# A change to a kernel

A Trainium2 kernel in raw Bass. Each change is traced through the code before it is run; then its result is given, and at the end why.

## The inputs

From the reference program:

~~~python
D_MODEL = 1024
BATCH = 1
SEQ = 512
DEPTH = 2
CHUNK = 64
N_MIXERS = 2
EPS = 1e-6
RET_HEADS = 4
RET_QK_DIM = D_MODEL // RET_HEADS
RET_V_DIM = 2 * D_MODEL // RET_HEADS
RET_QK_WIDTH = RET_HEADS * RET_QK_DIM
RET_WIDTH = RET_HEADS * RET_V_DIM
ROPE_BASE = 10000.0
ATT_HEADS = 16
ATT_HEAD_DIM = 2 * D_MODEL // ATT_HEADS
ATT_WIDTH = ATT_HEADS * ATT_HEAD_DIM
LEFT_CHUNKS = 8
BAND = (LEFT_CHUNKS + 1) * CHUNK
MAX_REL = 2 * CHUNK
N_RET_LAYERS = (DEPTH + 1) // 2
N_ATT_LAYERS = DEPTH // 2
DEPTH_2 = 1
D_MIX = 1024
GDN_HEADS = 4
GDN_HEAD_DIM = 128
GDN_WIDTH = 512
GDN_CONV = 4
GDN_CHUNK = 64
DSA_HEADS = 4
DSA_HEAD_DIM = 64
DSA_WIDTH = 256
DSA_Q_RANK = 256
DSA_KV_RANK = 128
IDX_HEADS = 4
IDX_DIM = 64
DSA_TOPK_MAX = 256
Q_BLOCK = 128
CONV_CH = 256
CONV_WIDTH = 31
MEM_LEN = 256
XA_HEADS = 4
XA_HEAD_DIM = 128
XA_WIDTH = 512
D_FF = 4 * D_MODEL
N_IN = 3 * GDN_WIDTH + GDN_WIDTH + 2 * GDN_HEADS + DSA_Q_RANK + DSA_KV_RANK + IDX_DIM + IDX_HEADS + 2 * CONV_CH
def setup_inputs(seed=0):
    out = dict(first_inputs(seed))
    for name, value in second_inputs(seed + 1).items():
        if name != "x":
            out[name + "_2"] = value
    return out
def setup_inputs(seed=0):
    import zlib
    import numpy as np
    out = dict(_drawn_inputs(seed))
    spreads = {}
    factors = {'att_q_g': 6.611,
     'att_k_g': 7.118,
     'norm_mix_2': 3.734,
     'gdn_norm_2': 8.0,
     'dsa_q_norm_2': 8.0,
     'dsa_k_norm_2': 8.0,
     'conv_dw_b_2': 6.028,
     'conv_ln_g_2': 28.724,
     'conv_ln_b_2': 22.474,
     'norm_mem_2': 8.0,
     'norm_cross_2': 8.0,
     'xa_q_norm_2': 8.0,
     'xa_k_norm_2': 8.0,
     'norm_mlp_2': 12.751}
    for name, (base, spread) in spreads.items():
        noise = np.random.default_rng([zlib.crc32(name.encode()), seed]).standard_normal(out[name].shape)
        drawn = base * np.exp(spread * noise) if base else spread * noise
        out[name] = __import__('jax').numpy.asarray(drawn.astype(out[name].dtype))
    for name, factor in factors.items():
        out[name] = (out[name] * factor).astype(out[name].dtype)
    return out
~~~

## The kernel

This version passes the check below. Parts that the changes do not touch are left out, as marked.

~~~python
from contextlib import ExitStack
import numpy as np
import concourse.bass as bass
from concourse import mybir
ALU = mybir.AluOpType
ACT = mybir.ActivationFunctionType
AX = mybir.AxisListType
F32 = mybir.dt.float32
F32R = mybir.dt.float32r
I32 = mybir.dt.int32
P = 128
D = 1024
S = 512
KT = D // P
NT = S // P
# ... lines 16 to 20 left out
GH, GD = 4, 128
# ... lines 22 to 24 left out
MEM = 256
# ... lines 26 to 28 left out
RING = 4
# ... lines 30 to 68 left out
    def done(self, name=None):
        self.count += 1
        if name is not None:
            self.marks[name] = (self.count, self.loop)
        return self.sem, 1
# ... lines 74 to 80 left out
    def at(self, name, i=None):
        value, loop = self.known.get(name, (1, None))
        if loop is None:
            return self.sem, value
        per, start, first = self.known["loop " + loop]
        return self.sem, (i - first) * per + value
# ... lines 87 to 95 left out
def build(nc, ins, out, known):
    ctx = ExitStack()
    with ctx:
        def sb(name, shape, dt=F32, where=ctx):
            return where.enter_context(nc.sbuf_tensor(name, shape, dt))
        def sem(name):
            return ctx.enter_context(nc.semaphore(name))
# ... lines 103 to 114 left out
        xT = sb("xT", [P, KT, S])
# ... lines 116 to 120 left out
        goz = nc.alloc_sbuf_tensor_at("gdn_o_gated", [P, NT, GH, P], F32, offset=nc.sbuf_base - 2 * KT * S * 4)
# ... lines 122 to 124 left out
        wh = sb("wh", [P, RING, KT, P], F32R)
        wl = sb("wl", [P, RING, KT, P], F32R)
        ident = const[:, 0:P]
# ... lines 128 to 133 left out
        acc = [ctx.enter_context(nc.psum_tensor(f"acc{b}", [P, S], F32)) for b in range(2)]
        sc = [ctx.enter_context(nc.psum_tensor(f"sc{b}", [P, S], F32)) for b in range(2)]
        ob = [ctx.enter_context(nc.psum_tensor(f"ob{b}", [P, S], F32)) for b in range(2)]
        st = ctx.enter_context(nc.psum_tensor("st", [P, S], F32))
        bc = ctx.enter_context(nc.psum_tensor("bc", [P, S], F32))
        raw_full = [sem(f"raw_full{s}") for s in range(RING)]
        high_done = sem("high_done")
        split_done = sem("split_done")
        unit_used = sem("unit_used")
# ... lines 143 to 145 left out
        decay_in, bias_in, mem_in = sem("decay_in"), [sem("bias_in0"), sem("bias_in1")], sem("mem_in")
# ... lines 147 to 151 left out
        PE = Steps(sem("tensor_steps"), known.get("PE", {}))
        AC = Steps(sem("scalar_steps"), known.get("AC", {}))
        V = Steps(sem("vector_steps"), known.get("V", {}))
# ... lines 155 to 159 left out
        def at(name, shape, offset, dt=F32):
            size = 4
            for n in shape[1:]:
                size *= n
            assert offset + size <= REGION, (name, offset + size)
            return nc.alloc_sbuf_tensor_at(name, shape, dt, offset=region + offset)
# ... lines 166 to 170 left out
        ADA_PART = [(1, 0), (1, 4), (0, 0), (0, 4)]
# ... lines 172 to 199 left out
        Mh = at("Mh", [P, KT, S], 0, F32R)
        Ml = at("Ml", [P, KT, S], 16 * KB, F32R)
# ... lines 202 to 245 left out
        m_tok = at("mem_tok", [P, 2, D], 32 * KB)
        mT = at("mem_t", [P, KT, MEM], 40 * KB)
# ... lines 248 to 269 left out
        MIX_COLUMN = {"gate": 2764, "u": 2508, "cq": 2056, "ckv": 2312, "q": 0, "k": 512, "v": 1024, "z": 1536}
# ... lines 271 to 287 left out
        U = {}
# ... lines 289 to 293 left out
        def rows(w, k0, k1, c0, n=P):
            return w[k0 * P:k1 * P, bass.ds(c0, n)].rearrange("(k p) n -> p k n", p=P)
        def product(e, bank, u, c, rhs_high, rhs_low, start=True, stop=True, k1=KT, inputs=None, late=None, hook=None):
            s = c % RING
            e.wait_ge(split_done, u + 1)
            for k in range(k1):
                if inputs is not None:
                    e.wait_ge(*V.at(f"{inputs}h{k}"))
                if late is not None and late[0] == k:
                    e.wait_ge(*late[1])
                e.matmul(bank[:, :], wh[:, s, k, :], rhs_high(k), start=(start and k == 0), stop=False)
                e.matmul(bank[:, :], wh[:, s, k, :], rhs_low(k), start=False, stop=False)
                last = e.matmul(bank[:, :], wl[:, s, k, :], rhs_high(k), start=False,
                                stop=(stop and k == k1 - 1))
                if k == k1 - 1:
                    last.then_inc(unit_used, 1)
                if hook is not None:
                    hook(k)
        def feat(e, bank, u, c, inputs=None):
            product(e, bank, u, c, lambda k: hh[:, k, :], lambda k: hl[:, k, :], inputs=inputs)
        def pair(e, u, c, inputs=None, free=None, high=None, low=None, hooks={}):
# ... lines 315 to 318 left out
            for n, (b, k) in enumerate(order):
                s = (c + b) % RING
                if n in hooks:
                    hooks[n]()
                if k == 0:
                    e.wait_ge(split_done, u + b + 1)
# ... lines 325 to 328 left out
                e.matmul(acc[b][:, :], wh[:, s, k, :], high[:, k, :], start=(k == 0), stop=False)
                e.matmul(acc[b][:, :], wh[:, s, k, :], low[:, k, :], start=False, stop=False)
                last = e.matmul(acc[b][:, :], wl[:, s, k, :], high[:, k, :], start=False, stop=(k == KT - 1))
                if k == KT - 1:
                    last.then_inc(unit_used, 1)
        def tok(e, u, c, tag, free, lh=hh, ll=hl, tiles=NT, between=None, banks=acc):
            s = c % RING
            assert s % 2 == 0
            e.wait_ge(split_done, u + 2)
            for t in range(tiles):
# ... lines 339 to 341 left out
                for k in range(KT):
                    h, l = lh[:, k, t * P:(t + 1) * P], ll[:, k, t * P:(t + 1) * P]
                    e.matmul(o, h, wh[:, s:s + 2, k, :], start=(k == 0), stop=False)
                    e.matmul(o, h, wl[:, s:s + 2, k, :], start=False, stop=False)
                    last = e.matmul(o, l, wh[:, s:s + 2, k, :], start=False, stop=(k == KT - 1))
                if t == tiles - 1:
                    last.then_inc(unit_used, 2)
# ... lines 349 to 352 left out
        def columns(e, x, c0, start, stop, name=None, n=NT, parts=P, of=None):
            for t in range(n):
                last = e.matmul(st[:, c0 + t:c0 + t + 1], x[:, t * P:(t + 1) * P],
# ... lines 356 to 360 left out
        def turned_squares(e, x, bank, name):
            for t in range(NT):
                last = e.transpose(bank[:, t * P:(t + 1) * P], x[:, t * P:(t + 1) * P], ident)
            last.then_inc(*PE.done(name))
        def step(e, ins, steps, name=None):
            ins.then_inc(*steps.done(name))
            e.wait_ge(*steps.last())
        def rsqrt(e, n, scale, name=None, c0=0):
            step(e, e.tensor_scalar(rs[:, 1, 0:n], st[:, c0:c0 + n], scale, EPS, ALU.mult, ALU.add), V)
# ... lines 370 to 380 left out
        def spread(e, name, n=NT, c0=0, bank=None):
            for t in range(n):
                last = e.transpose((bc if bank is None else bank)[:, t * P:(t + 1) * P],
                                   rs[:, 0, c0 + t:c0 + t + 1].to_broadcast([P, P]), ident)
            last.then_inc(*PE.done(name))
        def squares(e, tag, ready, xin=None, n=S):
            for k in range(KT):
# ... lines 388 to 390 left out
                e.activation(sq[:, k % 2, 0:n], (xT if xin is None else xin)[:, k, :], ACT.Square)\
# ... lines 392 to 400 left out
        def norm_spread(e, tag, nt=NT):
            e.wait_ge(*V.at(f"{tag}root"))
            spread(e, f"{tag}bc", nt)
# ... lines 404 to 406 left out
        def norm_vector(e, tag, g, bias=None, xin=None, normed=None, hhi=None, hlo=None, n=S):
            xin, normed, hhi, hlo = (xT, hn, hh, hl) if xin is None else (xin, normed, hhi, hlo)
# ... lines 409 to 433 left out
        def out_squares(e, tag, turns, tiles, before=None):
            with e.Fori(0, turns) as i:
# ... lines 436 to 438 left out
                for b in range(tiles):
                    e.wait_ge(*V.at(f"{tag}x{b}", i))
                    e.activation(sq[:, b % 2, :].unsqueeze(1), xT[:, bass.ds(i * tiles + b, 1), :], ACT.Square)\
                     .then_inc(*AC.done(f"{tag}sq{b}"))
                AC.leave(turns)
        def add_squares(e, tag, b, i):
            e.wait_ge(*AC.at(f"{tag}sq{b}", i))
            e.wait_ge(*V.last())
            e.tensor_tensor(dg[:, :], dg[:, :], sq[:, b % 2, :], ALU.add).then_inc(*V.done(f"{tag}ss{b}"))
        def flat_high(e, tag, name, j, g):
            e.wait_ge(*V.at(f"{name}x{j}"))
# ... lines 450 to 456 stand in the diff
                                   op0=ALU.mult, op1=ALU.subtract).then_inc(*V.done(f"{tag}h{j}"))
        def out_tensor(e, tag, free, ready, gaps=None, between=None):
            c = U[tag]
            def turn(i):
                for half in range(2):
                    for b in range(2):
                        if half == 0:
# ... lines 464 to 466 left out
                        product(e, ob[b], c + i * 4 + 2 * half + b, c + 2 * half + b,
# ... lines 468 to 479 left out
        def out_vector(e, tag, gate, between=None, sums=True):
# ... lines 481 to 483 left out
            with e.Fori(0, KT // 2) as i:
                V.enter(tag, i)
                for b in range(2):
                    x = xT[:, bass.ds(i * 2 + b, 1), :]
                    p = acc[b][:, :].unsqueeze(1)
                    e.wait_ge(unit_used, c + i * 4 + b + 3)
# ... lines 490 to 513 left out
        def _(e):
            def load(u, c, turn, src, k1=KT, n=P, col=0, k0=0):
                s = c % RING
                if c >= RING or not isinstance(turn, int):
                    e.wait_ge(split_done, u - RING + 1)
                e.dma_start(raw[:, s, k0:k1, col:col + n], src).then_inc(raw_full[s], 16)
            for t in range(NT):
                e.dma_start(x_tok[:, t, :], ins["x"][0, t * P:(t + 1) * P, :]).then_inc(x_in[t], 16)
            def load_ada0(n):
                part, k0 = ADA_PART[n]
                for j in range(KT // 2):
                    e.dma_start(ada_w0[n][:, 2 * j:2 * j + 2, :],
                                rows(ins["ada_w"][0], 2 * j, 2 * j + 2, part * D + k0 * P, S)).then_inc(ada_in[n][j], 16)
            load_ada0(0)
            load_ada0(1)
            w = ins["ret_w_in"][0]
# ... lines 530 to 543 left out
            for k in range(KT):
                e.dma_start(ada_g0[:, k, :], ins["ada_w"][0, k * P:(k + 1) * P, 2 * D:3 * D]).then_inc(gate_in[k], 16)
# ... lines 546 to 548 left out
            def load_out(name, w, r0=0):
                with e.Fori(0, KT // 2) as i:
                    for j in range(4):
                        c = U[name] + j
                        k0 = r0 + 8 * (j // 2)
                        load(c + i * 4, c, i, rows(w, k0, k0 + 8, (i * 2 + j % 2) * P))
            load_out("ret_out", ins["ret_w_out"][0])
            w1 = ins["att_w_in"][0]
# ... lines 557 to 560 left out
            load_out("att_out", ins["att_w_out"][0])
            wm = ins["w_in_2"][0]
            for p, (name, j) in enumerate(MIX):
                u = U["mix"] + p
                if name == "small":
                    load(u, u, 0, rows(ins["w_small"], 0, KT, 0))
                else:
                    c0 = MIX_COLUMN[name] + j * P
                    load(u, u, 0, wm[:, c0:c0 + P].rearrange("(k p) n -> p k n", p=P))
            def load_flat(name, w, k1, turns):
                with e.Fori(0, turns) as i:
                    for j in range(4):
                        c = U[name] + j
                        load(c + i * 4, c, i, rows(w, 0, k1, (i * 4 + j) * P), k1=k1)
            load_flat("mix_out", ins["w_out_2"][0], KT, 2)
            load_flat("xa_k", ins["xa_wkv_2"][0], KT, 1)
            load_flat("xa_q", ins["xa_wq_2"][0], KT, 1)
            load_flat("xa_v", ins["xa_wkv_2"][0][:, XH * XD:], KT, 1)
            load_flat("xa_out", ins["xa_wo_2"][0], 4, 2)
            for half in range(2):
                w = ins["mlp_w1_2"][0][:, half * 2048:(half + 1) * 2048]
                load_flat(f"mlp_in{half}", w, KT, 4)
                load_out(f"mlp_out{half}", ins["mlp_w2_2"][0], 16 * half)
            PARTS = [(0, 2), (2, 4), (4, 6), (6, 7), (7, 8)]
            for k0, k1 in PARTS:
                e.wait_ge(*AC.at(f"outc{k1 - 1}"))
                e.dma_start(out.rearrange("b (t p) d -> p (b t) d", p=P)[:, :, k0 * P:k1 * P],
                            x_tok[:, :, k0 * P:k1 * P]).then_inc(out_done, 16)
            e.wait_ge(out_done, 16 * len(PARTS))
        @block.gpsimd
        def _(e):
            def split(s, turn, k1=KT):
                u = turn * RING + s
                e.wait_ge(raw_full[s], turn * 16 + 16)
                if not isinstance(turn, int):
                    e.wait_ge(unit_used, u - RING + 1)
                    e.sem_inc(slot_free, 1)
                e.tensor_scalar(wh[:, s, 0:k1, :], raw[:, s, 0:k1, :], 1.0, 1.0, ALU.mult, ALU.mult).then_inc(high_done, 1)
                e.wait_ge(high_done, u + 1)
                for k0 in range(0, k1, KT // 2):
                    low = e.tensor_tensor(wl[:, s, k0:k0 + KT // 2, :], raw[:, s, k0:k0 + KT // 2, :],
                                          wh[:, s, k0:k0 + KT // 2, :].bitcast(F32), ALU.subtract)
                low.then_inc(split_done, 1)
# ... lines 604 to 611 left out
            def split_high(u):
                s = u % RING
                e.wait_ge(raw_full[s], u // RING * 16 + 16)
                e.wait_ge(unit_used, u - RING + 1)
                e.sem_inc(slot_free, 1)
                e.tensor_scalar(wh[:, s, :, :], raw[:, s, :, :], 1.0, 1.0, ALU.mult, ALU.mult).then_inc(high_done, 1)
            def split_low(u, half):
                s, k0 = u % RING, half * KT // 2
# ... lines 620 to 622 left out
                if half:
                    low.then_inc(split_done, 1)
# ... lines 625 to 651 left out
            e.wait_ge(unit_used, U["mix"] + len(MIX))
# ... lines 653 to 671 left out
        def _(e):
            count_from(e, AC)
            e.dma_start(small[:, :], ins["small"]).then_inc(small_in, 16)
            e.dma_start(const[:, :], ins["const"]).then_inc(const_in, 16)
            e.dma_start(pos[:, :], ins["positions"].to_broadcast([P, S])).then_inc(pos_in, 16)
# ... lines 677 to 691 left out
            e.dma_start(dec[:, :], ins["decay"][0]).then_inc(decay_in, 16)
            e.dma_start(glev[:, :, :], ins["levels"].rearrange("p (l n) -> p l n", l=LEVELS)).then_inc(levels_in, 16)
# ... lines 694 to 702 left out
            with e.Fori(0, RH) as i:
# ... lines 704 to 706 left out
                for j, dst in enumerate((q_[:, 0, :], q_[:, 1, :], k_[:, 0, :], k_[:, 1, :])):
                    e.wait_ge(unit_used, c + j + 1)
                    e.activation(dst, (acc + ob)[j][:, :], ACT.Copy).then_inc(*AC.done(f"r_qk{j}"))
                for n in range(2):
                    for b in range(2):
                        if b == 0:
                            e.wait_ge(*PE.at(f"r_v{n}", i))
                        else:
                            e.wait_ge(unit_used, c + 6 + 2 * n)
# ... lines 716 to 718 left out
                def gate(n):
                    e.wait_ge(unit_used, c + 9 + n)
# ... lines 721 to 741 left out
            def load_ada1(k):
                if k >= 2:
                    e.wait_ge(*V.at(f"ada1sum{k - 2}"))
                e.dma_start(ada_w1[:, k % 2, :], ins["ada_w"][1, k * P:(k + 1) * P, :]).then_inc(ada1_in[k % 2], 16)
            def ret_out_square(n):
# ... lines 747 to 749 left out
                e.activation(sq[:, n % 2, :], xT[:, n, :], ACT.Square).then_inc(*AC.done(f"ret_outsq{n}"))
# ... lines 751 to 767 left out
            def att_evict(i, t, j):
                c = U["att"] + i * 8
                dst = (aq, ak)[j // 2][:, j % 2, :]
                e.wait_ge(unit_used, c + j + 1)
# ... lines 772 to 792 left out
            def att_value(i, t, b):
                c = U["att"] + i * 8
                e.wait_ge(*(PE.at(f"{t}v", i) if b == 0 else (unit_used, c + 6)))
# ... lines 796 to 799 left out
            def att_gate(i, t, h):
                e.wait_ge(unit_used, U["att"] + i * 8 + 7 + h)
# ... lines 802 to 843 left out
            for n in range(KT):
# ... lines 845 to 847 left out
                e.activation(sq[:, n % 2, :], xT[:, n, :], ACT.Square).then_inc(*AC.done(f"att_outsq{n}"))
                e.activation(ph[:, n, :], xT[:, n, :], ACT.Copy, scale=sm("norm_mix", n, 1)).then_inc(*AC.done(f"nphi{n}"))
            e.dma_start(wqb[:, :, :], ins["dsa_w_qb_2"][0].rearrange("(k p) n -> p k n", p=P)).then_inc(dsa_w_in, 16)
            e.dma_start(wqi[:, :, :], ins["dsa_w_qi_2"][0].rearrange("(k p) n -> p k n", p=P)).then_inc(dsa_w_in, 16)
# ... lines 852 to 854 left out
            def mix_evict(p):
                name, j = MIX[p]
                x = acc[p % 2]
                e.wait_ge(*(V.at(f"nms{p}") if p < 2 else (unit_used, U["mix"] + p + 1)))
# ... lines 859 to 918 left out
            for p in range(len(MIX)):
# ... lines 920 to 922 left out
                if p == 1:
                    for k in range(3, KT):
                        mix_high(k)
                    for a, b in ((0, 0), (DD, 0), (2 * DD, DD)):
                        e.dma_start(wkvb[:, a:a + DD], ins["dsa_w_kvb_2"][0][:, b:b + DD]).then_inc(dsa_w_in, 16)
# ... lines 928 to 997 left out
            for j in range(2):
                e.wait_ge(*V.at(f"c_y{j}"))
                e.activation(Mh[:, 6 + j, :], co[:, j, :], ACT.Copy, scale=0.5).then_inc(*AC.done(f"c_hi{j}"))
# ... lines 1001 to 1023 left out
            def dsa_high(g):
                e.wait_ge(*PE.at(f"d_o{g}"))
                e.activation(Mh[:, 4 + g, :], bc[:, :], ACT.Copy).then_inc(*AC.done(f"d_hi{g}"))
            for n in range(SLOTS + 2):
# ... lines 1028 to 1032 left out
                if 1 <= n <= SLOTS:
# ... lines 1034 to 1036 left out
                    e.activation(gX[:, (n - 1) % 2, :, :], heads(sc[(n - 1) % 2]), ACT.Copy)\
# ... lines 1038 to 1058 left out
                    if t == 1:
                        e.wait_ge(*V.at("g_z3"))
                    e.activation(gwT[:, t, :, :], heads(ob[t % 2]), ACT.Copy, scale=-1.0).then_inc(*AC.done(f"g_wc{t}"))
            for t in range(NT):
                e.wait_ge(*PE.at(f"g_vn{t}"))
                e.activation(gvn[:, t % 2, :, :], heads(sc[t % 2]), ACT.Copy).then_inc(*AC.done(f"g_vnc{t}"))
                e.wait_ge(*PE.at(f"g_o{t}"))
                if t >= 2:
# ... lines 1067 to 1085 stand in the diff
            for j in range(KT):
                flat_high(e, "nx", "mix_out", j, "norm_cross")
                if j >= 2:
                    e.wait_ge(*V.at(f"mix_outss{j - 2}"))
                e.activation(sq[:, j % 2, :], xT[:, j, :], ACT.Square).then_inc(*AC.done(f"mix_outsq{j}"))
                if 1 <= j <= 4:
                    memory_out(2 * j - 2)
                    memory_out(2 * j - 1)
# ... lines 1094 to 1096 left out
            for h in range(XH):
                e.wait_ge(unit_used, U["xa_k"] + 1 + h)
                e.wait_ge(*(PE.at(f"x_cols{h + 2}") if h >= 2 else V.at(f"mix_outss{KT - 2 + h}")))
                e.activation(sq[:, h % 2, 0:MEM], ob[h % 2][:, 0:MEM], ACT.Square).then_inc(*AC.done(f"x_sq{h + 4}"))
                e.activation(xk[:, h, :], ob[h % 2][:, 0:MEM], ACT.Copy).then_inc(*AC.done(f"x_k{h}"))
            def cross_values(j):
                e.wait_ge(unit_used, U["xa_v"] + 2 + 2 * j)
                e.activation(xv[:, :, j * 256:(j + 1) * 256], acc[j][:, :].rearrange("p (t n) -> p t n", t=2),
                             ACT.Copy).then_inc(*AC.done(f"x_v{j}"))
            def cross_query(h):
                e.wait_ge(unit_used, U["xa_q"] + 1 + h)
# ... lines 1108 to 1124 left out
            for h in range(XH):
# ... lines 1126 to 1131 left out
                e.activation(Mh[:, h, :], ob[h % 2][:, :], ACT.Copy).then_inc(*AC.done(f"x_hi{h}"))
            for j in range(KT):
                flat_high(e, "nf", "xa_out", j, "norm_mlp")
                e.activation(fsq[:, j, :], xT[:, j, :], ACT.Square).then_inc(*AC.done(f"nfsq{j}"))
            for half in range(2):
                if half:
                    e.wait_ge(*PE.at("nfbc"))
                    e.activation(fscale[:, :], bc[:, :], ACT.Copy).then_inc(*AC.done("nfscale"))
                    e.wait_ge(unit_used, U["mlp_out0"] + 16)
                with e.Fori(0, 4) as i:
                    AC.enter(f"mlp{half}_scalar", i)
                    for j in range(4):
                        b = j % 2
                        e.wait_ge(unit_used, U[f"mlp_in{half}"] + j + 1 + i * 4)
# ... lines 1146 to 1156 left out
        def _(e):
            count_from(e, PE)
            e.wait_ge(const_in, 16)
            for t in range(NT):
                e.wait_ge(x_in[t], 16)
                for half in range(2):
                    if t >= 1:
                        e.wait_ge(*AC.at(f"x{2 * t + half - 2}"))
                    for k in range(4):
                        last = e.transpose(ob[half][:, k * P:(k + 1) * P],
                                           x_tok[:, t, (4 * half + k) * P:(4 * half + k + 1) * P], ident)
                    last.then_inc(*PE.done(f"x{2 * t + half}"))
            def ada_part(n):
                if n >= 2:
                    e.wait_ge(*V.at(f"mod0{n - 2}"))
                for k in range(KT):
                    if k % 2 == 0:
                        e.wait_ge(ada_in[n][k // 2], 16)
                    last = e.matmul(sc[n % 2][:, :], cond[:, 0, k:k + 1].to_broadcast([P, P]), ada_w0[n][:, k, :],
# ... lines 1176 to 1182 left out
            with e.Fori(0, RH) as i:
# ... lines 1184 to 1192 left out
                for n in range(NT):
                    if n >= 2:
                        e.wait_ge(*V.at(f"r_s{n - 2}", i))
                    for d in range(2):
                        last = e.matmul(sc[n % 2][:, 0:(NT - n) * P], k_[:, d, n * P:(n + 1) * P],
# ... lines 1198 to 1220 left out
                spread(e, "r_bc")
# ... lines 1222 to 1255 left out
            def att_scores(i, t, h, n):
# ... lines 1257 to 1263 left out
                e.matmul(sc[n % 2][:, 0:(n + 1) * P], aq[:, h, n * P:(n + 1) * P], ak[:, h, 0:(n + 1) * P],
                         start=True, stop=True).then_inc(*PE.done(f"{t}sc{h}{n}"))
# ... lines 1266 to 1320 left out
            def att_vg(i, t):
# ... lines 1322 to 1331 left out
                e.wait_ge(*V.at(f"{t}k0", i))
# ... lines 1333 to 1495 left out
            for p in range(len(MIX)):
# ... lines 1497 to 1537 left out
                if p == 21:
                    e.wait_ge(*V.at("g_roots"))
                    spread(e, "c_bc", c0=32)
# ... lines 1541 to 1562 left out
            def dsa_transposes(g, h, part):
# ... lines 1564 to 1566 left out
                else:
                    e.wait_ge(*(V.at("d_lo0") if g else AC.at("g_vb3")))
                a = 0
                for n in range(*TURNED[part]):
                    for m in range(n, NT):
                        last = e.transpose(bc[:, a:a + P], dS[:, h, QOFF[m] + n * P:QOFF[m] + (n + 1) * P], ident)
# ... lines 1573 to 1581 left out
            def inverse_back(n):
                e.wait_ge(*(V.at(f"g_TT{n - 4}") if n >= 4 else G.at(f"g_TT0{n}")))
                e.wait_ge(*(AC.at(f"g_Tc{n - 2}") if n >= 2 else V.at(f"g_QKT{n + 2}")))
                for h in range(GH):
                    last = e.transpose(ob[n % 2][:, h * P:(h + 1) * P], gTT[:, n % NT, h, :], ident)
                last.then_inc(*PE.done(f"g_T{n}"))
            def inverse_left(n):
# ... lines 1589 to 1591 left out
                for h in range(GH):
                    last = e.matmul(sc[n % 2][:, h * P:(h + 1) * P], gMT[:, n % 2, h, :], gT[:, n % 2, h, :],
# ... lines 1594 to 1621 left out
            def scan_values(t):
# ... lines 1623 to 1627 left out
                for h in range(GH):
                    last = e.matmul(sc[t % 2][:, h * P:(h + 1) * P], gTT[:, t, h, :], gvtok[:, t, h, :],
# ... lines 1630 to 1632 left out
            def scan_correction(t):
                e.wait_ge(*V.at(f"g_S{t - 1}"))
                e.wait_ge(*AC.at(f"g_wc{t}"))
                for h in range(GH):
                    last = e.matmul(sc[t % 2][:, h * P:(h + 1) * P], gwT[:, t, h, :], gst[(t - 1) % 2][:, h, :],
# ... lines 1638 to 1664 left out
                    o = ob[t % 2][:, h * P:(h + 1) * P]
                    last = e.matmul(o, gvn[:, t % 2, h, :], gQKT[:, t, h, :], start=True, stop=(t == 0))
                    if t:
                        last = e.matmul(o, gst[(t - 1) % 2][:, h, :], gqkv[:, h, t * P:(t + 1) * P], start=False, stop=True)
                last.then_inc(*PE.done(f"g_o{t}"))
            def scan_squares(t):
                e.wait_ge(*AC.at(f"g_osq{t}"))
                for h in range(GH):
# ... lines 1673 to 1684 stand in the diff
                if t + 2 < NT:
                    scan_values(t + 2)
                if t:
# ... lines 1688 to 1722 stand in the diff
                if k == 0:
                    e.wait_ge(mem_in, 16)
# ... lines 1725 to 1731 stand in the diff
                    memory_turned(2 * j)
                    memory_turned(2 * j + 1)
                if j == 3:
                    norm_spread(e, "nk", 2)
# ... lines 1736 to 1742 stand in the diff
                        e.wait_ge(*V.at(f"nkh{k}"))
                    o = ob[h % 2][:, 0:MEM]
                    e.matmul(o, wh[:, u % RING, k, :], mh[:, k, :], start=(k == 0), stop=False)
                    e.matmul(o, wh[:, u % RING, k, :], ml[:, k, :], start=False, stop=False)
                    last = e.matmul(o, wl[:, u % RING, k, :], mh[:, k, :], start=False, stop=(k == KT - 1))
                last.then_inc(unit_used, 1)
                if h:
# ... lines 1750 to 1754 left out
            pair(e, U["xa_q"], U["xa_q"], "nx", [V.at(f"mix_outx{KT - 2 + b}") for b in range(2)],
# ... lines 1756 to 1758 left out
            for h in range(XH):
                spread(e, f"x_bc{h}", 2, c0=16 + 2 * h, bank=(bc, ob[0], ob[1], sc[1])[h])
# ... lines 1761 to 1764 left out
            def cross_scores(h):
                if h == 0:
                    e.wait_ge(*V.at(f"x_kn{XH - 1}"))
                for n in range(2):
                    if h:
                        e.wait_ge(*V.at(f"x_s{h - 1}{n}"))
                    for t in range(2 * n, 2 * n + 2):
                        last = e.matmul(sc[n][:, (t % 2) * MEM:(t % 2 + 1) * MEM], xq[:, h, t * P:(t + 1) * P],
# ... lines 1773 to 1784 left out
            for h in range(XH):
# ... lines 1786 to 1791 left out
                for n in range(2):
                    if h:
                        e.wait_ge(*AC.at(f"x_ptc{h - 1}{n}"))
                    for t in range(NT):
                        last = e.transpose(bankx[n][:, t * P:(t + 1) * P], xS[:, h, t, n * P:(n + 1) * P], ident)
# ... lines 1797 to 1805 left out
            def turned(k):
# ... lines 1807 to 1809 left out
                for t in range(NT):
                    last = e.transpose(acc[k % 2][:, t * P:(t + 1) * P], xT[:, k, t * P:(t + 1) * P], ident)
# ... lines 1812 to 1835 left out
        def _(e):
# ... lines 1837 to 1867 left out
            def ada_part(n):
                part, k0 = ADA_PART[n]
                e.wait_ge(*PE.at(f"ada{n}"))
                picked = dg[:, :].rearrange("p (k n) -> p k n", k=4)
                step(e, e.tensor_tensor(picked, sc[n % 2][:, :].rearrange("p (k n) -> p k n", k=4),
                                        ident.unsqueeze(1).to_broadcast([P, 4, P]), ALU.mult), V)
                m = mod[:, 0, part, k0:k0 + 4]
                step(e, e.tensor_reduce(m, picked, AX.X, ALU.add), V)
                step(e, e.tensor_tensor(m, m, sm("ada_b0", part * KT + k0, 4), ALU.add), V, f"mod0{n}")
                if part == 1:
                    step(e, e.scalar_tensor_tensor(out=gain[:, 0, k0:k0 + 4], in0=m, scalar=1.0,
                                                   in1=sm("norm_g0", k0, 4), op0=ALU.add, op1=ALU.mult), V)
            def normed(k):
                e.scalar_tensor_tensor(out=hn[:, k, :], in0=xT[:, k, :], scalar=gain[:, 0, k:k + 1], in1=bc[:, :],
# ... lines 1882 to 1958 left out
            def ret_out_add(n):
                e.wait_ge(unit_used, U["ret_out"] + n // 2 * 4 + n % 2 + 3)
# ... lines 1961 to 1996 left out
            def att_scores(i, t, h, n):
                x = aS[:, h, QOFF[n]:QOFF[n] + (n + 1) * P]
                r = h * 4 + n
                e.wait_ge(*PE.at(f"{t}sc{h}{n}", i))
# ... lines 2001 to 2081 left out
            def att_out_add(n):
                e.wait_ge(unit_used, U["att_out"] + n // 2 * 4 + n % 2 + 3)
# ... lines 2084 to 2110 left out
            def mix_scaled(p):
                e.wait_ge(*V.at("nmscale"))
                e.wait_ge(unit_used, U["mix"] + p + 1)
# ... lines 2114 to 2137 left out
            def conv_tap(j, k):
                w_ = small[:, cw + j * CONVW + CONVW - 1 - k:cw + j * CONVW + CONVW - k]
                if k == 0:
                    e.wait_ge(*V.at(f"c_in{j}"))
                    e.tensor_scalar(co[:, j, :], sc[j][:, :], w_, None, ALU.mult).then_inc(*V.done(f"c_{k}{j}"))
# ... lines 2143 to 2207 left out
            def bank(x):
                return x[:, :].rearrange("p (h n) -> p h n", h=GH)
# ... lines 2210 to 2295 left out
            for t in range(NT):
                gdn_rows(t, "g_kk", sc + ob, gAT, "g_AT")
# ... lines 2298 to 2313 left out
            e.wait_ge(unit_used, U["mix"] + len(MIX))
            for t in (2, 3, 0, 1):
                gdn_rows(t, "g_kq", sc + ob, gQKT, "g_QKT")
# ... lines 2317 to 2347 left out
            def dsa_low(g):
                e.wait_ge(*AC.at(f"d_hi{g}"))
                e.tensor_tensor(Ml[:, 4 + g, :], bc[:, :], Mh[:, 4 + g, :].bitcast(F32), ALU.subtract)\
# ... lines 2351 to 2390 left out
            def gated(t):
                e.wait_ge(*PE.at(f"g_o{t}"))
                e.wait_ge(*AC.at(f"g_osq{t}"))
                e.tensor_tensor(goz[:, t, :, :], bank(ob[t % 2]), gz[:, :, t * P:(t + 1) * P], ALU.mult)\
                 .then_inc(*V.done(f"g_goz{t}"))
            def out_roots(t0, t1, name):
                a, n = 4 * t0, 4 * (t1 - t0)
                e.wait_ge(*PE.at(f"g_ocols{t1 - 1}"))
                x, y = rs[:, 1, a:a + n], rs[:, 0, a:a + n]
                step(e, e.tensor_tensor(x, st[:, a:a + n], gc[:, 13, a:a + n], ALU.mult), V)
                step(e, e.tensor_scalar(x, x, EPS, None, ALU.add), V)
                roots(e, a, n, None)
                step(e, e.tensor_tensor(y, y, gc[:, 12, a:a + n], ALU.mult), V, name)
# ... lines 2404 to 2410 stand in the diff
                                Mh[:, 0:GH, t * P:(t + 1) * P].bitcast(F32), ALU.subtract).then_inc(*V.done(f"g_lo{t}"))
            for t in range(NT - 1):
                e.wait_ge(*PE.at(f"g_U{t}"))
                if t == 0:
                    e.tensor_copy(gst[0][:, :, :], bank(acc[0])).then_inc(*V.done("g_S0"))
                else:
                    if t >= 2:
                        e.wait_ge(*PE.at(f"g_o{t - 1}"))
                    e.wait_ge(*V.at(f"g_S{t - 1}"))
                    for h in range(GH):
                        r = 4 * t + h
                        e.scalar_tensor_tensor(out=gst[t % 2][:, h, :], in0=gst[(t - 1) % 2][:, h, :],
# ... lines 2423 to 2434 stand in the diff
            low(2)
            low(3)
            def mix_out_sum(j):
                e.wait_ge(*AC.at(f"mix_outsq{j}"))
                if j == 0:
                    e.tensor_copy(dg[:, :], sq[:, 0, :]).then_inc(*V.done("mix_outss0"))
                else:
                    e.wait_ge(*V.at(f"mix_outss{j - 1}"))
                    e.tensor_tensor(dg[:, :], dg[:, :], sq[:, j % 2, :], ALU.add).then_inc(*V.done(f"mix_outss{j}"))
            def memory_normed(k):
                e.scalar_tensor_tensor(out=mn[:, k, :], in0=mT[:, k, :], scalar=sm("norm_mem", k, 1), in1=bc[:, 0:MEM],
# ... lines 2446 to 2449 left out
            for j in range(KT):
                flat_add(e, "mix_out", j)
# ... lines 2452 to 2469 left out
            for h in range(XH):
                e.wait_ge(*PE.at(f"x_bc{h}"))
                e.tensor_tensor(xk[:, h, :], xk[:, h, :], (bc, ob[0], ob[1], sc[1])[h][:, 0:MEM], ALU.mult)\
# ... lines 2473 to 2485 left out
            def cross_softmax(h):
                for t in range(NT):
                    e.wait_ge(*PE.at(f"x_sc{h}{t // 2}"))
                    r = 4 * h + t
                    e.tensor_scalar(xS[:, h, t, :], sc[t // 2][:, (t % 2) * MEM:(t % 2 + 1) * MEM],
# ... lines 2491 to 2496 left out
            def cross_low(h):
                e.wait_ge(*AC.at(f"x_hi{h}"))
                e.tensor_tensor(Ml[:, h, :], ob[h % 2][:, :], Mh[:, h, :].bitcast(F32), ALU.subtract)\
# ... lines 2500 to 2526 left out
            def mlp_out(half):
                c = U[f"mlp_out{half}"]
                with e.Fori(0, KT // 2) as i:
                    V.enter(f"mlp_out{half}", i)
                    for b in range(2):
                        x = xT[:, bass.ds(i * 2 + b, 1), :]
                        e.wait_ge(unit_used, c + i * 4 + b + 3)
# ... lines 2534 to 2556 left out
def constants():
# ... lines 2558 to 2563 left out
    put("ident", i == j)
# ... lines 2565 to 2610 left out
def program(nc, given):
    ins = {name: nc.dram_tensor(f"in_{name}", list(v.shape), mybir.dt.from_np(v.dtype), kind="ExternalInput").ap()
# ... lines 2613 to 2615 left out
def kernel(**inputs):
# ... lines 2617 to 2621 left out
    for _ in range(2):
        nc = bacc.Bacc("TRN2", target_bir_lowering=False, num_devices=1, dynamic_dma_scratch_size=1024)
        ins, out = program(nc, given)
# ... lines 2625 to 2627 left out
~~~

## The check

Each version is built for the chip and then run in the instruction-level simulator with its race detector on. The run must end, and the outputs must be finite and agree with the reference within bounds. A version can fail by a data race, a semaphore race, a deadlock, NaN or inf, wrong values, a read of memory that it has not written, or a refusal by the build. The simulator fills memory that was never written with NaN and refuses most reads of bytes that still belong to an earlier tile.

## Change 1, to the kernel above

~~~diff
--- before.py
+++ after.py
@@ -450,7 +450,8 @@
             e.activation(hh[:, j, :], xT[:, j, :], ACT.Copy, scale=sm(g, j, 1)).then_inc(*AC.done(f"{tag}hi{j}"))
         def flat_add(e, name, j):
             e.wait_ge(unit_used, U[name] + j + 1)
-            e.tensor_tensor(xT[:, j, :], acc[j % 2][:, :], xT[:, j, :], ALU.add).then_inc(*V.done(f"{name}x{j}"))
+            bank = (bc, acc[1], acc[0], ob[0], acc[1], acc[0], acc[1], acc[0])[j] if name == "mix_out" else acc[j % 2]
+            e.tensor_tensor(xT[:, j, :], bank[:, :], xT[:, j, :], ALU.add).then_inc(*V.done(f"{name}x{j}"))
         def flat_low(e, tag, j, g):
             e.wait_ge(*AC.at(f"{tag}hi{j}"))
             e.scalar_tensor_tensor(out=hl[:, j, :], in0=xT[:, j, :], scalar=sm(g, j, 1), in1=hh[:, j, :].bitcast(F32),
@@ -1067,19 +1068,19 @@
                     e.wait_ge(*PE.at(f"g_ocols{t - 2}"))
                 e.activation(sq[:, t % 2, :].rearrange("p (h n) -> p h n", h=GH), heads(ob[t % 2]), ACT.Square)\
                  .then_inc(*AC.done(f"g_osq{t}"))
-            for t in range(NT):
-                e.wait_ge(*V.at(f"g_y{t}"))
-                e.activation(Mh[:, 0:GH, t * P:(t + 1) * P], goz[:, t, :, :], ACT.Copy).then_inc(*AC.done(f"g_hi{t}"))
-            e.wait_ge(*V.at(f"g_lo{GH - 1}"))
-            e.dma_start(m_tok[:, :, :], ins["mem_2"].rearrange("b (t p) d -> p (b t) d", p=P)).then_inc(mem_in, 16)
+                if t == 2:
+                    e.dma_start(m_tok[:, :, :], ins["mem_2"].rearrange("b (t p) d -> p (b t) d", p=P)).then_inc(mem_in, 16)
             def memory_out(k):
                 e.wait_ge(*PE.at(f"m{k}"))
-                e.activation(mT[:, k, :], ob[k % 2][:, 0:MEM], ACT.Copy).then_inc(*AC.done(f"m{k}"))
+                e.activation(mT[:, k, :], sc[k % 2][:, 0:MEM], ACT.Copy).then_inc(*AC.done(f"m{k}"))
             e.wait_ge(mem_in, 16)
             for n in range(2):
                 if n:
                     e.wait_ge(*AC.at("nkss0"))
                 e.activation(msq[:, :], m_tok[:, n, :], ACT.Square, accum_out=tc[:, n, 0:1]).then_inc(*AC.done(f"nkss{n}"))
+            for t in range(NT):
+                e.wait_ge(*V.at(f"g_y{t}"))
+                e.activation(Mh[:, 0:GH, t * P:(t + 1) * P], goz[:, t, :, :], ACT.Copy).then_inc(*AC.done(f"g_hi{t}"))
             def memory_high(k):
                 e.wait_ge(*V.at(f"nkt{k}"))
                 e.activation(mh[:, k, :], mn[:, k, :], ACT.Copy).then_inc(*AC.done(f"nkhi{k}"))
@@ -1673,12 +1674,34 @@
                     last = e.matmul(st[:, 4 * t + h:4 * t + h + 1], sq[:, t % 2, h * P:(h + 1) * P], ones[:, 0:1],
                                     start=True, stop=True)
                 last.then_inc(*PE.done(f"g_ocols{t}"))
+            mix_bank = [bc, acc[1], acc[0], ob[0], acc[1], acc[0], acc[1], acc[0]]
+            def mix_out_part(j, ks):
+                u = U["mix_out"] + j
+                for k in ks:
+                    if k == 4:
+                        e.wait_ge(split_done, u + 1)
+                        e.wait_ge(*V.at("d_lo0"))
+                    if k == 5:
+                        e.wait_ge(*V.at("d_lo1"))
+                    e.matmul(mix_bank[j][:, :], wh[:, u % RING, k, :], Mh[:, k, :], start=(k == 4), stop=False)
+                    e.matmul(mix_bank[j][:, :], wh[:, u % RING, k, :], Ml[:, k, :], start=False, stop=False)
+                    last = e.matmul(mix_bank[j][:, :], wl[:, u % RING, k, :], Mh[:, k, :], start=False, stop=(k == 3))
+                    if k == 3:
+                        last.then_inc(unit_used, 1)
             scan_values(0)
             scan_keys(1)
             scan_values(1)
             scan_keys(2)
             scan_keys(3)
             for t in range(NT):
+                if t == 0:
+                    mix_out_part(0, (4,))
+                if t == 1:
+                    mix_out_part(0, (6,))
+                if t == 2:
+                    mix_out_part(0, (7,))
+                if t == NT - 1:
+                    mix_out_part(0, (5,))
                 if t < NT - 1:
                     scan_update(t)
                 scan_out(t)
@@ -1688,35 +1711,32 @@
                     scan_squares(t - 1)
                 if t < NT - 1:
                     scan_correction(t + 1)
-            def mix_out_half(j, k0):
-                u = U["mix_out"] + j
-                if k0:
-                    e.wait_ge(split_done, u + 1)
-                    e.wait_ge(*V.at("d_lo1"))
-                for k in range(k0, k0 + 4):
-                    e.matmul(acc[j][:, :], wh[:, u % RING, k, :], Mh[:, k, :], start=(k == 4), stop=False)
-                    e.matmul(acc[j][:, :], wh[:, u % RING, k, :], Ml[:, k, :], start=False, stop=False)
-                    last = e.matmul(acc[j][:, :], wl[:, u % RING, k, :], Mh[:, k, :], start=False, stop=(k == 3))
-                if k0 == 0:
-                    last.then_inc(unit_used, 1)
-            mix_out_half(0, 4)
+            mix_out_part(1, (4,))
+            scan_squares(NT - 1)
+            mix_out_part(1, (5, 6, 7))
+            mix_out_part(2, (4,))
             for t in range(NT):
-                if t == 2:
-                    scan_squares(NT - 1)
-                    mix_out_half(1, 4)
-                e.wait_ge(*V.at("g_oroots0" if t < NT - 1 else "g_oroots1"))
+                e.wait_ge(*V.at("g_oroots"))
                 if t >= 2:
                     e.wait_ge(*V.at(f"g_y{t - 2}"))
-                spread(e, f"g_obc{t}", c0=4 * t, bank=(bc, sc[0])[t % 2])
+                spread(e, f"g_obc{t}", c0=4 * t, bank=sc[t % 2])
+                if t == 1:
+                    mix_out_part(2, (5,))
+                if t == 2:
+                    mix_out_part(2, (6,))
+            mix_out_part(2, (7,))
+            e.wait_ge(*V.at("g_goz2"))
+            mix_out_part(3, (4, 5, 6, 7))
             def out_flat(name, ready, k1, between=None):
                 e.wait_ge(*ready)
                 for j in range(KT):
-                    if j >= 2:
-                        e.wait_ge(*V.at(f"{name}x{j - 2}"))
-                    if name == "mix_out" and j < 2:
-                        mix_out_half(j, 0)
+                    if name == "mix_out" and j < 4:
+                        mix_out_part(j, range(4))
                     else:
-                        product(e, acc[j % 2], U[name] + j, U[name] + j, lambda k: Mh[:, k, :], lambda k: Ml[:, k, :], k1=k1)
+                        bank = acc[j % 2] if name != "mix_out" else mix_bank[j]
+                        if j >= 2:
+                            e.wait_ge(*V.at(f"{name}x{j - 3 if name == 'mix_out' and j < 6 else j - 2}"))
+                        product(e, bank, U[name] + j, U[name] + j, lambda k: Mh[:, k, :], lambda k: Ml[:, k, :], k1=k1)
                     if between is not None and j:
                         between(j - 1)
             def memory_turned(k):
@@ -1725,7 +1745,7 @@
                 if k >= 2:
                     e.wait_ge(*AC.at(f"m{k - 2}"))
                 for t in range(2):
-                    last = e.transpose(ob[k % 2][:, t * P:(t + 1) * P], m_tok[:, t, k * P:(k + 1) * P], ident)
+                    last = e.transpose(sc[k % 2][:, t * P:(t + 1) * P], m_tok[:, t, k * P:(k + 1) * P], ident)
                 last.then_inc(*PE.done(f"m{k}"))
             def memory_steps(j):
                 if j < 4:
@@ -1736,7 +1756,7 @@
             out_flat("mix_out", V.at(f"g_lo{GH - 1}"), KT, memory_steps)
             for h in range(XH):
                 u = U["xa_k"] + h
-                e.wait_ge(*AC.at(f"m{KT - 2 + h}" if h < 2 else f"x_k{h - 2}"))
+                e.wait_ge(*(V.at(f"mix_outx{3 if h == 0 else 4}") if h < 2 else AC.at(f"x_k{h - 2}")))
                 e.wait_ge(split_done, u + 1)
                 for k in range(KT):
                     if h == 0:
@@ -2404,7 +2424,7 @@
             def scaled(t):
                 e.wait_ge(*PE.at(f"g_obc{t}"))
                 e.scalar_tensor_tensor(out=goz[:, t, :, :], in0=goz[:, t, :, :], scalar=gc[:, 14, 0:1],
-                                       in1=bank((bc, sc[0])[t % 2]), op0=ALU.mult, op1=ALU.mult).then_inc(*V.done(f"g_y{t}"))
+                                       in1=bank(sc[t % 2]), op0=ALU.mult, op1=ALU.mult).then_inc(*V.done(f"g_y{t}"))
             def low(t):
                 e.wait_ge(*AC.at(f"g_hi{t}"))
                 e.tensor_tensor(Ml[:, 0:GH, t * P:(t + 1) * P], goz[:, t, :, :],
@@ -2423,12 +2443,11 @@
                                                scalar=gc[:, 9, r:r + 1], in1=acc[t % 2][:, h * P:(h + 1) * P],
                                                op0=ALU.mult, op1=ALU.add).then_inc(*V.done(f"g_S{t}"))
                 gated(t)
-            out_roots(0, NT - 1, "g_oroots0")
             gated(NT - 1)
+            out_roots(0, NT, "g_oroots")
             scaled(0)
             scaled(1)
             low(0)
-            out_roots(NT - 1, NT, "g_oroots1")
             scaled(2)
             low(1)
             scaled(3)
~~~

### Trace

1. The diff, hunk by hunk.
 - `flat_add`: for `mix_out` the PSUM source becomes bc, acc1, acc0, ob0, acc1, acc0, acc1, acc0 for j = 0..7.
 - ScalarE: the `m_tok` DMA moves into the scan loop at t == 2 and loses its `g_lo3` wait. `memory_out` reads sc instead of ob. The `msq` squares move ahead of the `g_hi` copies.
 - TensorE: `mix_out_part` replaces `mix_out_half`. Parts of units 0 to 3 are placed inside and after the scan. `g_obc` goes to sc[t%2].
 - `out_flat`: new banks and new free waits.
 - `memory_turned` writes sc, and `xa_k` gets new bank waits.
 - VectorE: `scaled` reads sc[t%2], and one `out_roots(0, NT, "g_oroots")` replaces two calls.

2. Accumulation flags. Unit 0 runs k = 4, 6, 7, 5, then 0..3. `start=(k == 4)` is on its first matmul and `stop=(k == 3)` on its last. Units 1 to 3 run 4..7, then 0..3. Does a second open group clear the first one's bits? The Trainium skill's PSUM page says that a starting matmul clears its whole bank on the written quadrants. The open groups sit in bc, acc1, acc0 and ob0, which are four banks, so nothing is cleared across groups.

3. Counters. `last.then_inc(unit_used, 1)` fires only at k == 3, and `out_flat` reaches k == 3 for j = 0, 1, 2, 3 in order. `flat_add` waits for U + j + 1, so each count still means its own unit. Units 0..3 need `split_done` u + 1, with four ring slots. `unit_used` for those slots' previous tenants is already met by the mix units, so a fourth split needs no new TensorE progress through `unit_used`. The GpSimd lines between the mix wait and these splits are left out, so whether they wait on the scan is not shown.

4. acc banks. The scan's `g_U` uses acc0 for t = 0 and 2, and acc1 for t = 1. Are they free when parts 1 and 2 start? `scan_correction(t + 1)` waits for `g_S{t}`: at t = 1 it waits for S1, the reader of acc1, and at t = 2 for S2, the reader of acc0. Both waits precede `mix_out_part(1, (4,))`. Closed.

5. ob0. Part 3 writes ob0, last filled by `g_o2`. Its readers are `g_osq2` on ScalarE and `gated(2)` on VectorE. `gated` itself waits for `g_osq{t}`, and TensorE waits for `g_goz2`. Both readers are covered.

6. sc for `g_obc`. sc0 last held the t = 2 values and sc1 the t = 3 values, read by `g_vnc2` and `g_vnc3`. `g_oroots` needs `g_ocols3`, which needs `g_osq3`, issued after both copies with counted increments. For t = 2 and 3 the wait for `g_y{t - 2}` frees the bank. `scaled` reads the same index. Closed.

7. Roots. `out_roots(0, 4)` covers a = 0, n = 16 and waits for `g_ocols3`. TensorE issues `scan_squares(NT - 1)` before the spreads, needing only `g_osq3`, which needs `g_ocols1`. `gated(3)` now precedes the roots and needs only `g_o3` and `g_osq3`. ScalarE's `msq` needs only the DMA. No wait returns to a later instruction, so no cycle appears.

8. `out_flat` reuse. j = 4 (acc1) waits for x1 and j = 5 (acc0) for x2, through j - 3. j = 6 (acc1) waits for x4 and j = 7 (acc0) for x5, through j - 2. These are exactly the previous tenants. `xa_out` keeps j - 2 on acc[j % 2].

9. bc afterwards. `norm_spread(e, "nk", 2)` comes as `between(3)`, at j = 4. TensorE has waited for x1 there, and x0 precedes x1 on the VectorE count. Closed.

10. `pair` for `xa_q` frees acc0 with x6 and acc1 with x7, while j = 7 now sits in acc0. Can acc0 be overwritten before `mix_outx7` reads it? `xa_k` runs first on TensorE. Its h = 3 waits for `x_k1`. Before `x_k1`, ScalarE waited for `mix_outss7`, which needs `mix_outsq7`, which follows x7 through `flat_high`. So acc0 is read before `pair` starts.

11. Memory transposes. `memory_turned(0)` follows `wait_ge(*ready)` on `g_lo3`, after `g_y3`, the last sc reader. Later pairs wait for `m{k - 2}`. `xa_k` h = 0 waits for x3, the reader of ob0. For h = 1, ob1 last held `g_o3`, whose readers `g_osq3` and `g_goz3` precede the roots. The h = 0 loop waits up to `nkh7`, which derives from the last memory copy, so sc is free for the later scores.

12. bc at the start. `dsa_high(g)` and `dsa_low(g)` both read bc. Part 0's k = 4 starts bc at t = 0 with only `d_lo0` waited for; `d_lo1` is waited for at k = 5, when t = 3. Could `dsa_low(1)` still be reading? The VectorE loop from `g_U0` onwards is printed and has no `dsa_low`, so it precedes `g_S0`. That covers t = 1 onwards, including the c_lo operands for k = 6 and 7 if they precede `d_lo1`, as the old wait needed. For t = 0 the available cover is indirect: `g_wc1` waits for `g_z3`, and `scan_keys(3)` reuses ob1 after `g_wc1`. The scan's other waits and the place of `dsa_low(1)` relative to `g_z3` are left out. This stays open.

13. `m_tok` occupies 32 to 40 KB of the region, clear of Mh (0 to 16) and Ml (16 to 32). At t == 2 ScalarE has waited for `g_o2`, so the inverse work is over, but t = 3 still reads its scan buffers. Their offsets, and that of `msq`, are left out. The dropped `g_lo3` wait protects only what lay there, and no printed buffer overlaps.

14. Weighing. Every printed bank handover, count and wait closes, including the swapped acc0 and acc1 before `pair`. The riskiest new access is the t = 0 write to bc behind `d_lo0`. The only printed support is the `g_z3` chain through `scan_keys(3)`, and no printed line shows a violation. The next risk is the early `m_tok` load. The forecast is a pass, with a data race as the main alternative.

Verdict before the run: it passes the check (chance of passing: 60 in 100).

### Result

The version failed with a data race.

~~~text
PsumBankConflict: PSUM bank conflict (core 0): PE WRITE(bc) and the earlier DVE READ(bc) both use PSUM bank 7, partitions 0-31, and nothing orders them: the earlier instruction is DVE instruction #1114 and engine PE is only synchronized with DVE instructions through #1113.
Prior Instruction I-10409 : DVE TensorTensor wait:S[scalar_steps]>=772 out=[dt.float32r@Ml_88_set+2560:[[4096, 128], [1, 512]]] in=[dt.float32@bc_set:[[512, 128], [1, 512]], dt.float32@Mh_87_set+2560:[[4096, 128], [1, 512]]] op=AluOpType.subtract  update:S[vector_steps]++1
Current Instruction I-6840 :  PE Matmult wait:S[vector_steps]>=1217 out=[dt.float32@bc_set:[[512, 128], [1, 512]]] in=[dt.float32r@Mh_87_set+2048:[[4096, 128], [1, 512]], dt.float32r@wh_set+512:[[4096, 128], [1, 128]]] start_tensor_calc=True stop_tensor_calc=False tile_size=(128, 128) tile_position=(0, 0) 
~~~

## Trying a fix

Step 12 left this open. DVE #1114 writes `Ml` +2560 (5 × 512), so it is `dsa_low(1)` reading `bc`; PE's k = 4 matmul (`Mh` +2048) overwrites `bc` synchronized only through #1113. The opening matmul must itself wait for `d_lo1`, which then covers k = 5.

~~~diff
--- before.py
+++ after.py
@@ -1681,6 +1681,4 @@
                     if k == 4:
                         e.wait_ge(split_done, u + 1)
-                        e.wait_ge(*V.at("d_lo0"))
-                    if k == 5:
                         e.wait_ge(*V.at("d_lo1"))
                     e.matmul(mix_bank[j][:, :], wh[:, u % RING, k, :], Mh[:, k, :], start=(k == 4), stop=False)
~~~

With `d_lo1` counted before the first write to `bc`, both its VectorE read and, through `d_hi1`, the ScalarE read are over. The run reached that DVE read before the PE write, so `d_o1` is already behind PE and a deadlock is unlikely. What remains is a fault the first stop hid, chiefly the early `m_tok` load or the moved `msq` squares over scan buffers whose offsets are left out. Chance of passing: 72 in 100.

The patched version failed with a data race.

~~~text
RaceCondition: Single-core race (core 0)
WRITE(mem_tok_136) without proper synchronization with prior op READ(gdn_state1_135) which is DVE instruction #1122, but this WRITE is only synchronized with DVE instructions through #1120. The current op is SDMA packets on HWDGE queue of Activation (qActDynamicHW) engines 0,1,2,3,4,5,6,7,8,9,10,11,12,13,14,15 (#57 on engine 0).
Prior Instruction I-10423 : DVE TensorScalarPtr wait:S[vector_steps]>=1240 out=[dt.float32@gdn_state0_134_set:[[512, 128], [1, 128]]] in=[dt.float32@gdn_state1_135_set:[[512, 128], [1, 128]], dt.float32@gdn_cols_set+152:[[256, 128], [1, 1]], dt.float32@acc0_set:[[512, 128], [1, 128]]] op0=AluOpType.mult reverse0=False op1=AluOpType.add reverse1=False apply_transpose=False is_tensor_scalar_addr=False is_scalar_tensor_tensor=True is_tensor_tensor_scan=False negate_second_output=False  update:S[vector_steps]++1
[cut]
~~~

### A second try, on top of the first

The first fault is gone; one that it hid shows. The DMA into `mem_tok` overlaps `gdn_state1`, which DVE #1122 still reads; the DMA knows DVE only through #1120. #1122 writes `gdn_state0` from `gdn_state1` and `acc0`, so it is a head of the t = 2 update `g_S2`. ScalarE issues the load at `if t == 2:` after `g_o2`, and that wait does not count the whole update; the dropped `g_lo3` wait did. `g_S2` alone would leave TensorE's t = 3 reads of `gst[0]`, likely adjacent, and `gated(3)`'s read of `gz`, whose place is left out. A repair has to put the load behind all of these: at t = 3, ScalarE has waited for `g_o3`, and `g_goz3` follows the updates on VectorE. The message is cut after the prior instruction.

~~~diff
--- before.py
+++ after.py
@@ -1069,5 +1069,6 @@
                 e.activation(sq[:, t % 2, :].rearrange("p (h n) -> p h n", h=GH), heads(ob[t % 2]), ACT.Square)\
                  .then_inc(*AC.done(f"g_osq{t}"))
-                if t == 2:
+                if t == NT - 1:
+                    e.wait_ge(*V.at(f"g_goz{t}"))
                     e.dma_start(m_tok[:, :, :], ins["mem_2"].rearrange("b (t p) d -> p (b t) d", p=P)).then_inc(mem_in, 16)
             def memory_out(k):
~~~

`g_o3` ends TensorE's scan reads and `g_goz3` ends VectorE's state and `gz` reads, so the load meets no printed scan reader. It still precedes the roots and `g_lo3`, as the change intended. `gated(3)` needs only `g_o3` and `g_osq3`, both issued before the new wait, so no cycle arises. The remaining risk is `msq`, whose place is left out, or a later bank handover not yet reached by a run. Chance of passing: 77 in 100.

The patched version passed the check.

The run confirms both orderings together; the patched version was not run on a chip. The second repair orders more than the reported read needs. A wait for `g_S2` at t == 2 would cover that read. The move to t = 3 alone also covers it, because `g_o3` follows `scan_correction(3)`, which waits for `g_S2`. "A repair has to put the load behind all of these" was not shown: the places of `gst[0]` and `gz` are left out, so whether the load must follow their last reads stays open. `g_o3` does not end TensorE's scan reads either, since `scan_squares(NT - 1)` reads `sq` after it.

## Why change 1 failed

A bank's new writer must be ordered after the last reader, on every other engine, of the quadrants it writes, whatever its operands wait for. Before the change `mix_out_half` wrote acc, and in the printed lines bc was next written by `g_obc0`, behind the `d_lo1` wait.

A DMA into bytes shared with another buffer must likewise follow every earlier use of those bytes on the compute engines.

The Trainium skill's PSUM page says a TensorE write and a VectorE access to one bank and quadrant in overlap raise `PSUM_COLLISION`, and that colliding reads mostly return wrong data. The chip does not arbitrate, so an overlap there would do harm; it was not run on a chip.

The trace in hindsight. Step 12 found the exact pair, then left it open and leaned on "indirect" cover: "`g_wc1` waits for `g_z3`, and `scan_keys(3)` reuses ob1 after `g_wc1`". That cover holds only if `g_z3` follows `dsa_low(1)`, which no printed line shows, and the body of `scan_keys` is not printed either. The message shows that no such chain orders the pair. Step 14 then said that every printed bank handover closes and called the `g_z3` chain printed support, although step 12 had left this handover open.

Step 13 rightly left the offsets open, but its "no printed buffer overlaps" is false: the second message shows that `m_tok` overlaps `gdn_state1`, which is `gst[1]` in the printed code. It also looked ahead only to t = 3. At t == 2 VectorE's state update from `gst[1]` may still be to come: in the printed lines TensorE waits for `g_S2` only in `scan_correction(3)`, after `scan_out(2)`. The second message confirms that missing order; the overlap with `m_tok` rests on left-out offsets and came out only in the second run. Step 14 named the early load as the next risk.

To carry over. When an accumulation is moved to another PSUM bank and its parts are issued earlier, check that the first write is ordered, by its own wait or an earlier one, after the last access to that bank on every other engine, separately from the waits that protect its operands. When a load is issued earlier, check the same for every buffer that may share its bytes, on every engine.
